# A change to a kernel

A Trainium2 kernel in raw Bass. Each change is traced through the code before it is run; then its result is given, and at the end why.

## The inputs

From the reference program:

~~~python
D_MODEL = 1024
BATCH = 1
SEQ = 1024
DEPTH = 2
DEC_BATCH = 8
DEC_SEQ = 4
PAST_LEN = 256
PAGE_SIZE = 128
N_A_LAYERS = DEPTH // 2
N_B_LAYERS = DEPTH - N_A_LAYERS
POOL_WINDOWS = (2, 4, 8, 16)
N_POOL_GROUPS = len(POOL_WINDOWS)
POOL_GROUP_DIM = D_MODEL // N_POOL_GROUPS
POOL_BUF = max(POOL_WINDOWS) - 1
N_HEADS = 16
HEAD_DIM = D_MODEL // N_HEADS
D_FF = 4 * D_MODEL
Q_BLOCK = 128
EPS = 1e-6
FORGET_BIAS = 4.0
kernel_name = "yoco_pool_fox_decoder_step"
_drawn_inputs = setup_inputs
def setup_inputs(seed: int = 0) -> dict:
    key = jax.random.key(seed)
    ks = jax.random.split(key, 32)
    n_pages = PAST_LEN // PAGE_SIZE
    n_used = DEC_BATCH * n_pages
    n_pool = n_used + n_used // 4
    nrm = lambda k, shp, s: jax.random.normal(k, shp, jnp.float32) * s
    x_prompt = nrm(ks[0], (BATCH, SEQ, D_MODEL), 1.0)
    x_sample = nrm(ks[1], (DEC_BATCH, DEC_SEQ, D_MODEL), 1.0)
    state_pool = nrm(ks[2], (N_A_LAYERS, DEC_BATCH, POOL_BUF, D_MODEL), 1.0)
    cache_k = nrm(ks[3], (n_pool, PAGE_SIZE, N_HEADS, HEAD_DIM), 1.0)
    cache_v = nrm(ks[4], (n_pool, PAGE_SIZE, N_HEADS, HEAD_DIM), 1.0)
    cache_logf = jax.nn.log_sigmoid(FORGET_BIAS + nrm(ks[5], (n_pool, PAGE_SIZE, N_HEADS), 1.0))
    page_table = jax.random.permutation(ks[6], n_pool)[:n_used].reshape(DEC_BATCH, n_pages).astype(jnp.int32)
    g_pool = 1.0 + nrm(ks[7], (N_A_LAYERS, D_MODEL), 0.05)
    w_pool = nrm(ks[8], (N_A_LAYERS, N_POOL_GROUPS, POOL_GROUP_DIM, POOL_GROUP_DIM), POOL_GROUP_DIM ** -0.5)
    pool_scale = 1.0 + nrm(ks[9], (N_A_LAYERS, D_MODEL), 0.1)
    g_attn = 1.0 + nrm(ks[10], (N_B_LAYERS, D_MODEL), 0.05)
    w_q = nrm(ks[11], (N_B_LAYERS, D_MODEL, D_MODEL), D_MODEL ** -0.5)
    g_q = 1.0 + nrm(ks[12], (N_B_LAYERS, HEAD_DIM), 0.05)
    w_o = nrm(ks[13], (N_B_LAYERS, D_MODEL, D_MODEL), D_MODEL ** -0.5)
    g_kv = 1.0 + nrm(ks[14], (D_MODEL,), 0.05)
    w_k = nrm(ks[15], (D_MODEL, D_MODEL), D_MODEL ** -0.5)
    w_v = nrm(ks[16], (D_MODEL, D_MODEL), D_MODEL ** -0.5)
    g_k = 1.0 + nrm(ks[17], (HEAD_DIM,), 0.05)
    w_f = nrm(ks[18], (D_MODEL, N_HEADS), D_MODEL ** -0.5)
    b_f = FORGET_BIAS + nrm(ks[19], (N_HEADS,), 0.1)
    g_mlp = 1.0 + nrm(ks[20], (DEPTH, D_MODEL), 0.05)
    w_up = nrm(ks[21], (DEPTH, D_MODEL, D_FF), D_MODEL ** -0.5)
    w_down = nrm(ks[22], (DEPTH, D_FF, D_MODEL), D_FF ** -0.5)
    return {"x_prompt": x_prompt, "x_sample": x_sample, "state_pool": state_pool,
            "cache_k": cache_k, "cache_v": cache_v, "cache_logf": cache_logf, "page_table": page_table,
            "g_pool": g_pool, "w_pool": w_pool, "pool_scale": pool_scale,
            "g_attn": g_attn, "w_q": w_q, "g_q": g_q, "w_o": w_o,
            "g_kv": g_kv, "w_k": w_k, "w_v": w_v, "g_k": g_k, "w_f": w_f, "b_f": b_f,
            "g_mlp": g_mlp, "w_up": w_up, "w_down": w_down}
def setup_inputs(seed=0):
    import zlib
    import numpy as np
    out = dict(_drawn_inputs(seed))
    spreads = {}
    factors = {'cache_logf': 4.587, 'g_attn': 8.0, 'g_q': 8.0}
    for name, (base, spread) in spreads.items():
        noise = np.random.default_rng([zlib.crc32(name.encode()), seed]).standard_normal(out[name].shape)
        drawn = base * np.exp(spread * noise) if base else spread * noise
        out[name] = __import__('jax').numpy.asarray(drawn.astype(out[name].dtype))
    for name, factor in factors.items():
        out[name] = (out[name] * factor).astype(out[name].dtype)
    return out
~~~

## The kernel

This version passes the check below. Parts that the changes do not touch are left out, as marked.

~~~python
from contextlib import ExitStack
import concourse.bass as bass
from concourse import mybir
F32 = mybir.dt.float32
F32R = mybir.dt.float32r
BF16 = mybir.dt.bfloat16
I32 = mybir.dt.int32
ALU = mybir.AluOpType
ACT = mybir.ActivationFunctionType
AX = mybir.AxisListType.X
P = 128
BIG = 1.0e30
def decoder_step(nc, ins, outs):
    x_prompt, x_sample, state_pool = ins["x_prompt"], ins["x_sample"], ins["state_pool"]
    cache_k, cache_v, cache_logf = ins["cache_k"], ins["cache_v"], ins["cache_logf"]
    page_table = ins["page_table"]
    w_up, w_down = ins["w_up"], ins["w_down"]
    y_p, y_s, st_p, st_s, k_p, v_p, lf_p, k_s, v_s, lf_s = outs
    _, T, D = x_prompt.shape
    NB, TS, _ = x_sample.shape
    BUF = state_pool.shape[2]
    NPOOL, PAGE, NH, HD = cache_k.shape
    F = w_up.shape[2]
    S = NB * TS
    N = T + S
    KT = D // P
    NC = 3
    CH = N // NC
    GT = 4
    NG = F // (GT * P)
    NQ = T // P
    NTT = NQ + 1
    EXT = BUF + TS
    NE = BUF + T + NB * EXT
    NKEY = 2 * PAGE + S
    R = NH * TS
    EPS = 1e-6
    WINDOWS = (2, 4, 8, 16)
    assert PAGE == P and T % 512 == 0 and N % NC == 0 and S == 32 and HD == 64 and NG % 2 == 0
    def chunk(c):
        return slice(c * CH, (c + 1) * CH)
    with ExitStack() as ctx:
        base = (nc.sbuf_base + 31) // 32 * 32
        place = {"at": base}
        def region(nbytes):
            at = place["at"]
            place["at"] = at + (nbytes + 31) // 32 * 32
            return at
        def at(name, shape, dt, offset):
            return nc.alloc_sbuf_tensor_at(name, shape, dt, offset=(offset + 31) // 32 * 32)
        def sb(name, shape, dt):
            size = 4 if dt != BF16 else 2
            for s in shape[1:]:
                size *= s
            return at(name, shape, dt, region(size))
        def sem(name):
            return ctx.enter_context(nc.semaphore(name))
# ... lines 58 to 103 left out
        def att(name, shape, dt=F32):
            nonlocal a
            size = 4 if dt != BF16 else 2
            for s in shape[1:]:
                size *= s
            t = at(name, shape, dt, a)
            a += (size + 31) // 32 * 32
            return t
# ... lines 112 to 118 left out
        after = att("after", [P, 3, NKEY])
# ... lines 120 to 140 left out
        ps = ctx.enter_context(nc.psum_tensor("ps", [P, 8, 512], F32))
        cum_dram = nc.dram_tensor("cum_dram", [2, NH, T], F32, kind="Internal").ap()
        w_in = [sem(f"w_in{i}") for i in range(2)]
        w_split, w_used = sem("w_split"), sem("w_used")
        out_dma = sem("out_dma")
        const_ready, passed = sem("const_ready"), sem("passed")
        n_pool, n_mlp = 2, 2 * NG * GT
        n_of = {"pool": 0, "mlp0": n_pool, "q": n_pool + n_mlp}
        n_of["k"] = n_of["q"] + KT
        n_of["v"] = n_of["k"] + KT
        n_of["o"] = n_of["v"] + KT
        n_of["mlp1"] = n_of["o"] + KT
        pool_view = ins["w_pool"].rearrange("l (b g) (c p) d -> (l b) g p c d", b=2, p=P)
        def wait_past(eng, semaphore, value):
            if not isinstance(value, int) or value > 0:
                eng.wait_ge(semaphore, value)
        def apart(eng):
            eng.sem_inc(passed, 1)
        def weights_in(sp):
            def load(n, par, src, k, dst=None):
                if not isinstance(n, int) or n >= 2:
                    sp.wait_ge(w_split, n * 2 - 2)
                d = w_raw[:, par, :].rearrange("p (k c) -> p k c", k=k) if dst is None else dst
                sp.dma_start(d, src).then_inc(w_in[par], 16)
            for b in range(2):
                sp_wait = b
                for g in range(2):
                    d = w_raw[:, b, g * 512:(g + 1) * 512].rearrange("p (k c) -> p k c", k=2)
                    sp.dma_start(d, pool_view[b, g]).then_inc(w_in[b], 8 * 2)
            def up(l, n, par, u):
                v = w_up[l].rearrange("(k p) (u c) -> u p k c", p=P, c=P)
                load(n, par, v[bass.ds(u, 1)].rearrange("o p k c -> (o p) k c"), KT)
            def down(l, n, par, g, q):
                v = w_down[l].rearrange("(g k p) (q c) -> q g p k c", k=GT, p=P, c=2 * P)[q]
                load(n, par, v[bass.ds(g, 1)].rearrange("o p k c -> (o p) k c"), GT)
            def mlp(l):
                b0 = n_of[f"mlp{l}"]
                for j in range(GT):
                    up(l, b0 + j, j % 2, j)
                def group(g, n):
                    for j in range(GT):
                        up(l, n + j, j % 2, g * GT + (GT + j))
                    for q in range(GT):
                        down(l, n + (GT + q), q % 2, g, q)
                with sp.Fori(0, NG - 1, 1) as g:
                    group(g, g * (2 * GT) + (b0 + GT))
                for q in range(GT):
                    down(l, b0 + 2 * GT * NG - GT + q, q % 2, NG - 1, q)
            def square(name, w):
                v = w.rearrange("(k p) (u c) -> u p k c", p=P, c=P)
                with sp.Fori(0, KT // 2, 1) as i:
                    for j in range(2):
                        load(i * 2 + (n_of[name] + j), j, v[bass.ds(i * 2 + j, 1)].rearrange("o p k c -> (o p) k c"), KT)
            mlp(0)
            square("q", ins["w_q"][0])
            square("k", ins["w_k"])
            square("v", ins["w_v"])
            sample_sp(sp)
            prompt_sp(sp)
            square("o", ins["w_o"][0])
            mlp(1)
        n_blocks = n_of["mlp1"] + n_mlp
        def split_weights(pool, n0, count):
            def one(n, par, k16, first):
                pool.wait_ge(w_in[par], k16)
                if not first:
                    pool.wait_ge(w_used, n - 1)
                    apart(pool)
                pool.tensor_copy(w_hi[:, par, :], w_raw[:, par, :]).then_inc(w_split, 1)
                pool.wait_ge(w_split, n * 2 + 1)
                pool.tensor_tensor(w_lo[:, par, :], w_raw[:, par, :], w_hi[:, par, :].bitcast(F32),
                                   ALU.subtract).then_inc(w_split, 1)
            if n0 == 0:
                for n in range(2):
                    one(n, n, 32, True)
                n0, count = 2, count - 2
            if count:
                with pool.Fori(0, count // 2, 1) as i:
                    for j in range(2):
                        one(i * 2 + (n0 + j), j, i * 16 + (16 * (n0 // 2) + 32), False)
        def products(pe, par, cols, nk, c, bank, x_hi, x_lo, stride=P, off=0):
            for k in range(nk):
                at_ = off + k * stride
                wh, wl = w_hi[:, par, at_:at_ + P], w_lo[:, par, at_:at_ + P]
                for i, (w, x) in enumerate(((wl, x_hi), (wh, x_lo), (wh, x_hi))):
                    last = pe.matmul(ps[:, bank, 0:CH], w, x(k, c), start=(k == 0 and i == 0),
                                     stop=(k == nk - 1 and i == 2))
            return last
        def xh(k, c):
            return xn_hi[:, k, chunk(c)]
        def xl(k, c):
            return xn_lo[:, k, chunk(c)]
        class Norm:
            def __init__(self, name, gain, stats=True, tmp=norm_tmp, plain=False, ready=None, free=None):
                self.ready, self.free = ready, free
                self.name, self.gain, self.stats, self.tmp, self.plain = name, gain, stats, tmp, plain
                (self.sq, self.red, self.sum, self.root, self.rec, self.xn, self.hi, self.lo) = (
                    sem(f"{name}_{s}") if s not in (("xn", "hi", "lo") if plain else () if stats else
                                                    ("sq", "red", "sum", "root", "rec")) else None
                    for s in ("sq", "red", "sum", "root", "rec", "xn", "hi", "lo"))
            def act(self, act):
                def square(c):
                    act.activation(self.tmp[:, c], h[:, :, chunk(c)], ACT.Square).then_inc(self.sq, 1)
                def root(c):
                    act.wait_ge(self.sum, c + 1)
                    act.activation(rms[:, c], ps[:, c, 0:CH], ACT.Sqrt, bias=eps_c[:, 0:1],
                                   scale=1.0 / D).then_inc(self.root, 1)
                def hi(c):
                    act.wait_ge(self.xn, KT * (c + 1))
                    if self.free and c == 0:
                        act.wait_ge(*self.free)
                    act.activation(xn_hi[:, :, chunk(c)], self.tmp[:, c], ACT.Copy).then_inc(self.hi, 1)
                if self.ready:
                    act.wait_ge(*self.ready)
                if self.stats:
                    square(0)
                    square(1)
                    root(0)
                    square(2)
                    root(1)
                    if not self.plain:
                        hi(0)
                    root(2)
                    if not self.plain:
                        hi(1)
                        hi(2)
                else:
                    for c in range(NC):
                        hi(c)
            def pe(self, pe):
                if not self.stats:
                    return
                for c in range(NC):
                    pe.wait_ge(self.red, c + 1)
                    pe.matmul(ps[:, c, 0:CH], ones[:, :], tmp_b[:, c, :], start=True,
                              stop=True).then_inc(self.sum, 1)
            def dve(self, dve, write=None):
                def reduce(c):
                    dve.wait_ge(self.sq, c + 1)
                    dve.tensor_reduce(tmp_b[:, c, :], self.tmp[:, c].rearrange("p k t -> p t k"), AX,
                                      ALU.add).then_inc(self.red, 1)
# ... lines 282 to 298 left out
                    scale(0)
                    reduce(2)
                    scale(1)
                    scale(2)
                else:
                    for c in range(NC):
                        scale(c)
            def pool(self, pool):
                for c in range(NC):
                    pool.wait_ge(self.hi, c + 1)
                    pool.tensor_tensor(xn_lo[:, :, chunk(c)], self.tmp[:, c], xn_hi[:, :, chunk(c)].bitcast(F32),
                                       ALU.subtract).then_inc(self.lo, 1)
        mixed = sem("mixed")
        m_added = [sem("m0_added"), sem("m1_added")]
        o_added = sem("o_added")
        norm_pool = Norm("np", 0, tmp=pool_tmp, plain=True)
        norm_mlp = [Norm("nm0", 2, ready=(mixed, NC * KT)), Norm("nm1", 3, ready=(o_added, NC * KT))]
        norm_q = Norm("nq", 5, ready=(m_added[0], NC * KT * NG))
        norm_kv = Norm("nkv", 4, stats=False, ready=(norm_q.lo, NC), free=(w_used, n_of["k"]))
        class Mlp:
            def __init__(self, l):
                self.l, self.n0, self.norm = l, n_of[f"mlp{l}"], norm_mlp[l]
                name = f"m{l}"
                self.up_full, self.relu, self.sq, self.hi, self.lo = (sem(name + s) for s in ("uf", "re", "sq", "hi", "lo"))
                self.down_full, self.added = sem(name + "df"), m_added[l]
            def pe(self, pe):
                def up(g, first):
                    for j in range(GT):
                        pe.wait_ge(w_split, (g * (4 * GT) + (2 * (self.n0 + j + 1) - 2 * GT)) if not (first and g == 0)
                                   else 2 * (self.n0 + j + 1))
                        for c in range(NC):
                            if first and g == 0 and j == 0:
                                pe.wait_ge(self.norm.lo, c + 1)
                            if j >= 2:
                                pe.wait_ge(self.relu, g * (3 * GT) + (3 * (j - 2) + c + 1))
                            elif first and g == 1:
                                pe.wait_ge(self.relu, 3 * (GT - 2 + j) + c + 1)
                            elif not first:
                                pe.wait_ge(self.added, g * (3 * KT) + (-3 * KT + 3 * (-2 + j) + c + 1))
                            last = products(pe, j % 2, 0, KT, c, NC * (j % 2) + c, xh, xl)
                            last.then_inc(self.up_full, 1)
                        pe.drain().then_inc(w_used, 1)
                def down(g, slot):
                    pe.wait_ge(self.lo, g * (3 * GT) + 3 * GT)
                    for dm in range(KT):
                        par = (dm // 2) % 2
                        if dm % 2 == 0:
                            pe.wait_ge(w_split, nd(g, dm // 2) * 2 + 2)
                        for c in range(NC):
                            if dm < 2:
                                if isinstance(g, int) and g == NG - 1:
                                    pe.wait_ge(self.added, 3 * KT * (NG - 1) - 6 + 3 * dm + c + 1)
                                else:
                                    pe.wait_ge(self.relu, g * (3 * GT) + (3 * GT + 3 * (2 + dm) + c + 1))
                            else:
                                pe.wait_ge(self.added, g * (3 * KT) + (3 * (dm - 2) + c + 1))
                            for k in range(GT):
                                at_ = k * 2 * P + (dm % 2) * P
                                wh, wl = w_hi[:, par, at_:at_ + P], w_lo[:, par, at_:at_ + P]
                                hh, hl = hidden(g, k, c)
                                for i, (w, x) in enumerate(((wl, hh), (wh, hl), (wh, hh))):
                                    last = pe.matmul(ps[:, NC * (dm % 2) + c, 0:CH], w, x,
                                                     start=(k == 0 and i == 0), stop=(k == GT - 1 and i == 2))
                            last.then_inc(self.down_full, 1)
                        if dm % 2 == 1:
                            pe.drain().then_inc(w_used, 1)
                def nd(g, q):
                    if isinstance(g, int):
                        return self.n0 + (2 * GT * (g + 1) + q if g < NG - 1 else 2 * GT * NG - GT + q)
                    return g * (2 * GT) + (self.n0 + 2 * GT + q)
                def hidden(g, k, c):
                    return (hid_hi[:, self.half * GT + k, chunk(c)], hid_lo[:, self.half * GT + k, chunk(c)])
                self.two_a_turn(pe, up, down)
            def two_a_turn(self, eng, up, down):
                up(0, True)
                self.half = 0
                self.uhalf = 1
                up(1, True)
                down(0, 0)
                with eng.Fori(0, (NG - 2) // 2, 1) as i:
                    for odd in range(2):
                        self.uhalf = odd
                        up(i * 2 + (2 + odd), False)
                        self.half = 1 - odd
                        down(i * 2 + (1 + odd), None)
                self.half = (NG - 1) % 2
                down(NG - 1, None)
            def act(self, act):
                def up(g, first):
                    for j in range(GT):
                        for c in range(NC):
                            act.wait_ge(self.up_full, g * (3 * GT) + (3 * j + c + 1))
                            if not (first and g == 0 and j == 0):
                                act.wait_ge(self.sq, g * (3 * GT) + (3 * (j - 1) + c + 1))
                            act.activation(tmp_a[:, c, :], ps[:, NC * (j % 2) + c, 0:CH], ACT.Relu).then_inc(self.relu, 1)
                        for c in range(NC):
                            act.wait_ge(self.sq, g * (3 * GT) + (3 * j + c + 1))
                            act.activation(hid_hi[:, self.uhalf * GT + j, chunk(c)], tmp_b[:, c, :],
                                           ACT.Copy).then_inc(self.hi, 1)
                self.uhalf = 0
                self.two_a_turn(act, up, lambda g, s: None)
            def dve(self, dve):
                def up(g, first):
                    for j in range(GT):
                        for c in range(NC):
                            dve.wait_ge(self.relu, g * (3 * GT) + (3 * j + c + 1))
                            if not (first and g == 0 and j == 0):
                                dve.wait_ge(self.lo, g * (3 * GT) + (3 * (j - 1) + c + 1))
                            dve.tensor_tensor(tmp_b[:, c, :], tmp_a[:, c, :], tmp_a[:, c, :], ALU.mult).then_inc(self.sq, 1)
                        for c in range(NC):
                            dve.wait_ge(self.hi, g * (3 * GT) + (3 * j + c + 1))
                            dve.tensor_tensor(hid_lo[:, self.uhalf * GT + j, chunk(c)], tmp_b[:, c, :],
                                              hid_hi[:, self.uhalf * GT + j, chunk(c)].bitcast(F32),
                                              ALU.subtract).then_inc(self.lo, 1)
                def down(g, slot):
                    for dm in range(KT):
                        for c in range(NC):
                            dve.wait_ge(self.down_full, g * (3 * KT) + (3 * dm + c + 1))
                            if not (isinstance(g, int) and g == 0):
                                dve.wait_ge(self.added, g * (3 * KT) + (3 * dm + c + 1 - 3 * KT))
                            dve.tensor_tensor(h[:, dm, chunk(c)], ps[:, NC * (dm % 2) + c, 0:CH],
                                              h[:, dm, chunk(c)], ALU.add).then_inc(self.added, 1)
                self.uhalf = 0
                self.two_a_turn(dve, up, down)
        mlps = [Mlp(0), Mlp(1)]
        class Proj:
            def __init__(self, name, x_ready, norm=False, store=None, copied=None):
                self.name, self.n0, self.x_ready = name, n_of[name], x_ready
                self.norm, self.store = norm, store
                (self.full, self.copied, self.sq, self.sum, self.root, self.rec, self.done, self.tr, self.ev,
                 self.kept, self.sent) = (sem(f"p{name}_{s}") if self.needs(s) else None for s in
                                     ("full", "cp", "sq", "sum", "root", "rec", "done", "tr", "ev", "kept", "sent"))
                if copied is not None:
                    self.copied = copied
            def needs(self, s):
                return (s == "full" or (s == "cp" and self.name != "o")
                        or (s in ("sq", "sum", "root", "rec", "done") and bool(self.norm))
                        or (s in ("tr", "ev", "sent") and bool(self.store))
                        or (s == "kept" and bool(self.norm) and bool(self.store)))
            def pe(self, pe):
                def main(m, par, first):
                    pe.wait_ge(w_split, m * 2 + (2 * self.n0 + 2))
                    for c in range(NC):
                        if first:
                            if par == 0:
                                pe.wait_ge(*self.x_ready(c))
                        else:
                            pe.wait_ge(self.copied, m * 3 + (c + 1 - 6))
                        last = products(pe, par, 0, KT, c, NC * par + c, xh, xl)
                        last.then_inc(self.full, 1)
                    pe.drain().then_inc(w_used, 1)
                def sums(m, first):
                    if self.norm:
                        for c in range(NC):
                            pe.wait_ge(self.sq, m * 3 + (c + 1))
                            if c == 2:
                                pe.wait_ge(self.root, m * 3 + 1)
                            elif self.store and not first:
                                pe.wait_ge(self.ev, m * 3)
                            elif not self.store and not first:
                                pe.wait_ge(self.root, m * 3)
                            pe.matmul(ps[:, 6 + c % 2, 0:CH], block_ones[:, :], tmp_b[:, c, :], start=True,
                                      stop=True).then_inc(self.sum, 1)
                def turn(m, first):
                    if self.store:
                        for b in range(3):
                            if b == 0:
                                pe.wait_ge(self.done if self.norm else self.copied, m * 3 + 3)
                                if not self.norm and not first:
                                    pe.wait_ge(self.ev, m * 3)
                                if self.norm:
                                    pe.wait_ge(self.root, m * 3 + 3)
                            if b == 2:
                                pe.wait_ge(self.ev, m * 3 + 1)
                            src = tmp_a[:, :, :].rearrange("p c t -> p (c t)")
                            for t in range(4 * b, min(4 * b + 4, NTT)):
                                w = min(P, N - t * P)
                                last = pe.transpose(ps[0:w, 6 + b % 2, (t % 4) * P:(t % 4) * P + P],
                                                    src[:, t * P:t * P + w], ident[:, :])
                            last.then_inc(self.tr, 1)
                def after(m, first):
                    if self.store:
                        turn(m - 1, first)
                        sums(m, False)
                    else:
                        sums(m - 1, first)
                main(0, 0, True)
                if self.store:
                    sums(0, True)
                main(1, 1, True)
                after(1, True)
                with pe.Fori(1, KT // 2, 1) as i:
                    for j in range(2):
                        main(i * 2 + j, j, False)
                        after(i * 2 + j, False)
                if self.store:
                    turn(KT - 1, False)
                else:
                    sums(KT - 1, False)
            def tiles(self, eng, one):
                one(0, 0, True)
                one(1, 1, False)
                with eng.Fori(1, KT // 2, 1) as i:
                    for j in range(2):
                        one(i * 2 + j, j, False)
            def act(self, act):
                def one(m, par, first):
                    for c in range(NC):
                        act.wait_ge(self.full, m * 3 + (c + 1))
                        if first and self.name == "v":
                            act.wait_ge(proj_k.tr, 3 * KT)
                            act.wait_ge(proj_k.kept, KT)
                        if not first:
                            if self.store:
                                act.wait_ge(self.tr, m * 3)
                                if self.norm:
                                    act.wait_ge(self.kept, m)
                            elif self.norm:
                                act.wait_ge(self.done, m * 3 + (c + 1 - 3))
                        act.activation(tmp_a[:, c, :], ps[:, NC * par + c, 0:CH], ACT.Copy).then_inc(self.copied, 1)
                    if self.norm:
                        for c in range(NC):
                            act.wait_ge(self.sum, m * 3 + (c + 1))
                            act.activation(tmp_b[:, c, :], ps[:, 6 + c % 2, 0:CH], ACT.Sqrt, bias=eps_c[:, 0:1],
                                           scale=1.0 / HD).then_inc(self.root, 1)
                    if self.store:
                        for b in range(3):
                            act.wait_ge(self.tr, m * 3 + (b + 1))
                            if b == 0:
                                if not first:
                                    act.wait_ge(self.sent, m * 32)
                                elif self.name == "v":
                                    act.wait_ge(proj_k.sent, 32 * KT)
                                else:
                                    act.wait_ge(st_out, 16 * 2)
                            nt = min(4, NTT - 4 * b)
                            w = P if b < 2 else S
                            act.activation(o_tok[0:w, 4 * b:4 * b + nt, :],
                                           ps[0:w, 6 + b % 2, 0:nt * P].rearrange("p (t c) -> p t c", c=P),
                                           ACT.Copy).then_inc(self.ev, 1)
                        act.wait_ge(self.ev, m * 3 + 3)
                        dst_p, dst_s = self.store
                        act.dma_start(dst_p[bass.ds(m, 1)].rearrange("o p t c -> (o p) t c"),
                                      o_tok[:, 0:NQ, :]).then_inc(self.sent, 16)
                        act.dma_start(dst_s[bass.ds(m, 1)].rearrange("o p c -> (o p) c"),
                                      o_tok[0:S, NQ, :]).then_inc(self.sent, 16)
                self.tiles(act, one)
            def dve(self, dve):
                if not self.norm:
                    return
                gain, out = self.norm
                def one(m, par, first):
                    for c in range(NC):
                        dve.wait_ge(self.copied, m * 3 + (c + 1))
                        if not first:
                            dve.wait_ge(self.done, m * 3)
                        dve.tensor_tensor(tmp_b[:, c, :], tmp_a[:, c, :], tmp_a[:, c, :], ALU.mult).then_inc(self.sq, 1)
                    for c in range(NC):
                        dve.wait_ge(self.root, m * 3 + (c + 1))
                        dve.reciprocal(tmp_b[:, c, :], tmp_b[:, c, :]).then_inc(self.rec, 1)
                        dve.wait_ge(self.rec, m * 3 + (c + 1))
                        o = tmp_a[:, c, :] if self.store else out[:, bass.ds(m, 1), chunk(c)].rearrange("p o t -> p (o t)")
                        dve.scalar_tensor_tensor(o, tmp_a[:, c, :], gain, tmp_b[:, c, :], ALU.mult,
                                                 ALU.mult).then_inc(self.done, 1)
                self.tiles(dve, one)
            def pool(self, pool):
                out = self.norm[1]
                def keep(m):
                    pool.wait_ge(self.done, m * 3 + 3)
                    apart(pool)
                    pool.tensor_copy(out[:, bass.ds(m, 1), :].rearrange("p o t -> p (o t)"),
                                     tmp_a[:, :, :].rearrange("p c t -> p (c t)")).then_inc(self.kept, 1)
                return keep
        def rows(x_p, x_s):
            return (x_p[0].rearrange("(t p) h d -> p t (h d)", p=P).rearrange("p t (m c) -> m p t c", c=P),
                    x_s.rearrange("b t h d -> (b t) (h d)").rearrange("p (m c) -> m p c", c=P))
# ... lines 575 to 598 left out
        def ext_cols(k, kind):
            e = ext[:, k, :] if isinstance(k, int) else ext[:, k[0]:k[1], :]
            if kind == "p":
                return e[..., BUF:BUF + T]
            return e[..., BUF + T:].rearrange("p (b e) -> p b e", e=EXT)[..., BUF:]
        block = ctx.enter_context(nc.Block())
        def sample_pool(pool):
            pool.wait_ge(w_used, n_of["v"] + KT)
            pool.memset(q_bd[:, :], 0.0).then_inc(s_const, 1)
            pool.memset(after[:, :, :], 1.0).then_inc(s_const, 1)
            pool.memset(own[:, :, :, :], 1.0).then_inc(s_const, 1)
            pool.wait_ge(s_const, 3)
            pool.affine_select(out=after[:, 0, 0:P], in_=after[:, 0, 0:P], compare_op=ALU.is_gt, fill=0.0, base=0,
                               pattern=[[-1, P]], channel_multiplier=1).then_inc(s_const, 1)
            pool.memset(after[:, 0, P:NKEY], 0.0).then_inc(s_const, 1)
            pool.affine_select(out=after[:, 1, P:2 * P], in_=after[:, 1, P:2 * P], compare_op=ALU.is_gt, fill=0.0,
                               base=0, pattern=[[-1, P]], channel_multiplier=1).then_inc(s_const, 1)
            pool.memset(after[:, 1, 2 * P:NKEY], 0.0).then_inc(s_const, 1)
            pool.affine_select(out=after[:, 2, 2 * P:NKEY], in_=after[:, 2, 2 * P:NKEY], compare_op=ALU.is_gt,
                               fill=0.0, base=0, pattern=[[-1, S]], channel_multiplier=1).then_inc(s_const, 1)
            flat = own[:, :, :, :]
            pool.affine_select(out=flat, in_=flat, compare_op=ALU.is_ge, fill=0.0, base=0,
                               pattern=[[-TS, NB], [0, NH], [0, TS]], channel_multiplier=1).then_inc(s_const, 1)
            pool.wait_ge(s_const, 9)
            pool.affine_select(out=flat, in_=flat, compare_op=ALU.is_ge, fill=0.0, base=0,
                               pattern=[[TS, NB], [0, NH], [1, TS]], channel_multiplier=-1).then_inc(s_const, 1)
        def sample_sp(sp):
            sp.wait_ge(s_par, 16 * 7)
            sp.wait_ge(w_used, n_of["v"] + KT)
            sp.wait_ge(proj_v.sent, 32 * KT)
            sp.dma_start(v_new[:, :], v_s.rearrange("b t h d -> (b t) (h d)")).then_inc(s_in, 16)
            def sequence(b):
                pages = [sp.value_load(pt_sb[0:1, bass.ds(b * 2 + g, 1)], min_val=0, max_val=NPOOL - 1) for g in range(2)]
                wait_past(sp, s_full, b)
                for g, page in enumerate(pages):
                    sp.dma_start(k_pg[:, g, :], cache_k[bass.ds(page, 1)].rearrange("o p h d -> (o p) (h d)")).then_inc(s_pg, 16)
                    sp.dma_start(lf_pg[:, g, :], cache_logf[bass.ds(page, 1)].rearrange("o p h -> (o p) h")).then_inc(s_pg, 16)
                wait_past(sp, a_full, b)
                for g, page in enumerate(pages):
                    sp.dma_start(v_pg[:, g, :], cache_v[bass.ds(page, 1)].rearrange("o p h d -> (o p) (h d)")).then_inc(s_vg, 16)
# ... lines 639 to 641 left out
        def sample_pe(pe):
            def sequence(b):
# ... lines 644 to 656 left out
                for p in range(KT):
                    pe.matmul(ps[0:R, 4, 0:NKEY], q_bd[:, p * R:(p + 1) * R], kTa[:, p, :], start=(p == 0),
                              stop=False)
                for g in range(2):
                    pe.matmul(ps[0:R, 4, 0:NKEY], lf_pb[:, g, :, :].rearrange("p h t -> p (h t)"), after[:, g, :],
                              start=False, stop=False)
                pe.matmul(ps[0:R, 4, 0:NKEY], lf_new[:, :, :].rearrange("p h t -> p (h t)"), after[0:S, 2, :],
                          start=False, stop=False)
                pe.matmul(ps[0:R, 4, 2 * P:NKEY], neg_b[:, :, :].rearrange("p h t -> p (h t)"), ident[0:S, 0:S],
                          start=False, stop=True).then_inc(s_full, 1)
                pe.wait_ge(s_nrm, b + 1)
                wait_past(pe, p_ev, b * 2)
# ... lines 669 to 688 left out
            def sequence(b):
                for quad in range(4):
                    g, p0 = quad // 2, 4 * (quad % 2)
                    act.wait_ge(k_tr, b * 4 + (quad + 1))
                    act.activation(kTa[:, p0:p0 + 4, g * P:(g + 1) * P],
                                   ps[:, quad, :].rearrange("p (t c) -> p t c", c=P), ACT.Copy).then_inc(k_ev, 1)
                act.wait_ge(s_neg, b + 1)
                wait_past(act, p_tr, b)
                act.activation(p_s[:, :], ps[0:R, 4, 0:NKEY], ACT.Exp, bias=small[0:R, 1:2],
                               accum_out=small[0:R, 2:3]).then_inc(s_exp, 1)
# ... lines 699 to 701 left out
        def sample_dve(dve):
            dve.wait_ge(w_used, n_of["v"] + KT)
            dve.wait_ge(proj_k.kept, KT)
            dve.tensor_copy(kTa[:, :, 2 * P:NKEY], kT[:, :, T:N]).then_inc(s_cc, 1)
# ... lines 706 to 740 left out
        NP = NH // 2
        def pairs(eng, body):
            body(0, False)
            with eng.Fori(1, NP - 1, 1) as r:
                body(r, False)
            body(NP - 1, True)
        def prompt_sp(sp):
# ... lines 748 to 755 left out
            def head(r, e):
                hh = r * 2 + e
                sp.dma_start(q_aug[e][HD:HD + 1, :], cum_dram[0][bass.ds(hh, 1), :]).then_inc(rs[e][0], 16)
                sp.dma_start(k_aug[e][HD + 1:HD + 2, :], cum_dram[1][bass.ds(hh, 1), :]).then_inc(rs[e][0], 16)
            def values(r, e):
                hh = r * 2 + e
                sp.dma_start(v_h[e][:, :, :], vv[bass.ds(hh, 1)].rearrange("o p t d -> (o p) t d")).then_inc(rs[e][1], 16)
# ... lines 763 to 771 left out
        def prompt_pe(pe):
            def body(r, last_pair):
                def score(l):
# ... lines 775 to 786 left out
                    at_ = i * P % 512
                    pe.matmul(ps[:, b + i * P // 512, at_:at_ + P], ident_b[:, :], causal_b[:, :], start=False,
                              stop=True).then_inc(q_full, 1)
                def turn(l):
                    e, i = divmod(l, NQ)
                    pe.wait_ge(q_nrm, r * 16 + (l + 1))
                    for s in range(0, i + 1, 4):
                        wait_past(pe, t_ev, r * 24 + max(0, quads_before(l) + s // 4 - 1))
                        bank = 4 + (quads_before(l) + s // 4) % 2
                        for kb in range(s, min(s + 4, i + 1)):
                            last = pe.transpose(ps[:, bank, (kb - s) * P:(kb - s + 1) * P],
                                                probs[l % 2][:, kb * P:(kb + 1) * P], ident[:, :])
                        last.then_inc(t_full, 1)
                def weigh(e, g):
                    n_av = 2 * e + g
                    pe.wait_ge(t_ev, r * 24 + quads_before(NQ * e + 4 * g + 4))
                    pe.wait_ge([v_in, v_in2][e], r * 16 + 16)
                    wait_past(pe, o_ev, r * 4 + max(0, n_av - 1))
                    for kb in range(4 * g + 4):
                        lo = max(0, kb - 4 * g) * P
                        last = pe.matmul(ps[0:HD, 6 + n_av % 2, lo:512], v_h[e][:, kb, :], probsT[:, kb, lo:512],
                                         start=(kb == 0), stop=(kb == 4 * g + 3))
                    last.then_inc(o_full, 1)
# ... lines 810 to 818 left out
        def quads_before(l):
            return sum((i % NQ) // 4 + 1 for i in range(l))
        def prompt_act(act):
            def body(r, last_pair):
                def exp(l):
                    e, i = divmod(l, NQ)
                    n = (i + 1) * P
                    act.wait_ge(q_neg, r * 16 + (l + 1))
                    wait_past(act, t_full, r * 24 + quads_before(max(0, l - 1)))
                    act.activation(probs[l % 2][:, 0:n],
                                   ps[:, 2 * (l % 2):2 * (l % 2) + 2, :].rearrange("p b n -> p (b n)")[:, 0:n],
                                   ACT.Exp, bias=stat[:, 1, l % 2:l % 2 + 1],
                                   accum_out=stat[:, 2, l % 2:l % 2 + 1]).then_inc(q_exp, 1)
# ... lines 832 to 849 left out
        def prompt_dve(dve):
# ... lines 851 to 858 left out
            def build(r, e, used):
                if used is not None:
                    dve.wait_ge(q_full, used)
                    apart(dve)
                half = slice(HD * e, HD * e + HD)
                dve.tensor_copy(q_aug[e][0:HD, :], qT[half, bass.ds(r, 1), 0:T].rearrange("p o t -> p (o t)")).then_inc(aug, 1)
                dve.tensor_copy(k_aug[e][0:HD, :], kT[half, bass.ds(r, 1), 0:T].rearrange("p o t -> p (o t)")).then_inc(aug, 1)
            build(0, 0, None)
            build(0, 1, None)
            def body(r, last_pair):
# ... lines 869 to 878 left out
                def inv(l):
                    dve.wait_ge(q_exp, r * 16 + (l + 1))
                    wait_past(dve, q_nrm, r * 16 + max(0, l - 1))
                    dve.reciprocal(stat[:, 3, l % 2:l % 2 + 1], stat[:, 2, l % 2:l % 2 + 1]).then_inc(q_rec, 1)
                    n = (l % NQ + 1) * P
                    dve.wait_ge(q_rec, r * 16 + (l + 1))
                    dve.tensor_scalar(probs[l % 2][:, 0:n], probs[l % 2][:, 0:n], stat[:, 3, l % 2:l % 2 + 1], None,
                                      ALU.mult).then_inc(q_nrm, 1)
                def out(e, g):
                    n_av = 2 * e + g
                    dve.wait_ge(o_full, r * 4 + (n_av + 1))
                    apart(dve)
                    dve.tensor_copy(qT[HD * e:HD * e + HD, bass.ds(r, 1), 512 * g:512 * g + 512].rearrange("p o t -> p (o t)"),
                                    ps[0:HD, 6 + n_av % 2, :]).then_inc(o_ev, 1)
# ... lines 893 to 895 left out
                for l in range(2 * NQ):
# ... lines 897 to 900 left out
                    if l % 4 == 3:
                        out(l // NQ, (l % NQ) // 4)
                    if l % NQ == NQ - 1 and not last_pair:
                        build(r + 1, l // NQ, r * 16 + (l + 1))
            pairs(dve, body)
        def prompt_pool(pool):
            pool.wait_ge(a_ev, 2 * NB)
            pool.memset(zero_r[:, :], 0.0).then_inc(a_const, 1)
            pool.tensor_copy(ident_b[:, :], ident[:, :]).then_inc(a_const, 1)
            pool.memset(causal_b[:, :], 0.0).then_inc(a_const, 1)
            pool.wait_ge(a_const, 3)
            pool.affine_select(out=causal_b[:, :], in_=causal_b[:, :], compare_op=ALU.is_ge, fill=-BIG, base=0,
                               pattern=[[-1, P]], channel_multiplier=1).then_inc(a_const, 1)
        def norm_pool_squares(act):
            for n in range(2 * NTT):
# ... lines 916 to 918 left out
                act.activation(h[:, 4 * b:4 * b + 4, t * P:t * P + w],
                               ps[:, n % 4, :].rearrange("p (k c) -> p k c", c=P)[:, :, 0:w], ACT.Copy).then_inc(x_cp, 1)
                if t == 1 and b == 1:
                    act.wait_ge(vec_tr, 1)
                    act.activation(vecs[:, :], ps[:, 4, 0:6 * KT], ACT.Copy).then_inc(vec_cp, 1)
# ... lines 924 to 957 left out
        def _(pool):
            pool.memset(ident[:, :], 0.0).then_inc(const_ready, 1)
            pool.memset(ones[:, :], 1.0).then_inc(const_ready, 1)
            pool.memset(eps_c[:, :], EPS).then_inc(const_ready, 1)
            pool.memset(block_ones[:, :], 0.0).then_inc(const_ready, 1)
            pool.memset(ext[:, :, 0:BUF], 0.0).then_inc(const_ready, 1)
            pool.iota(cnt_i[:, :], pattern=[[1, 16]], base=1, channel_multiplier=0).then_inc(const_ready, 1)
            pool.wait_ge(const_ready, 6)
            pool.memset(block_ones[0:HD, 0:HD], 1.0).then_inc(const_ready, 1)
            pool.wait_ge(const_ready, 7)
            pool.memset(block_ones[HD:P, HD:P], 1.0).then_inc(const_ready, 1)
            pool.wait_ge(const_ready, 8)
            pool.affine_select(out=ident[:, :], in_=ident[:, :], compare_op=ALU.not_equal, fill=1.0, base=0,
                               pattern=[[-1, P]], channel_multiplier=1).then_inc(const_ready, 1)
            split_weights(pool, 0, n_of["mlp0"])
            split_weights(pool, n_of["mlp0"], 2)
            norm_mlp[0].pool(pool)
            split_weights(pool, n_of["mlp0"] + 2, n_mlp - 2)
            split_weights(pool, n_of["q"], 2)
            norm_q.pool(pool)
            split_weights(pool, n_of["q"] + 2, KT - 2)
            norm_kv.pool(pool)
            keep = proj_k.pool(pool)
            def k_block(i, j, n, k16, m):
                pool.wait_ge(w_in[j], k16)
                pool.wait_ge(w_used, n - 1)
                apart(pool)
                pool.tensor_copy(w_hi[:, j, :], w_raw[:, j, :]).then_inc(w_split, 1)
                pool.wait_ge(w_split, n * 2 + 1)
                pool.tensor_tensor(w_lo[:, j, :], w_raw[:, j, :], w_hi[:, j, :].bitcast(F32),
                                   ALU.subtract).then_inc(w_split, 1)
                if m is not None:
                    keep(m)
            n0 = n_of["k"]
            for j in range(2):
                k_block(0, j, n0 + j, 16 * ((n0 + j) // 2 + 1) + 16, None)
            pool.wait_ge(f_dve, 5)
            with pool.Fori(1, KT // 2, 1) as i:
                for j in range(2):
                    k_block(i, j, i * 2 + (n0 + j), i * 16 + (16 * (n0 // 2) + 32), i * 2 + (j - 2))
            split_weights(pool, n_of["v"], 2)
            keep(KT - 2)
            keep(KT - 1)
            split_weights(pool, n_of["v"] + 2, KT - 2)
            sample_pool(pool)
            prompt_pool(pool)
            split_weights(pool, n_of["o"], KT)
            split_weights(pool, n_of["mlp1"], 2)
            norm_mlp[1].pool(pool)
            split_weights(pool, n_of["mlp1"] + 2, n_mlp - 2)
        @block.tensor
        def _(pe):
            pe.wait_ge(const_ready, 9)
            for t in range(NTT):
                w = P if t < NQ else S
                pe.wait_ge(s_x[t % 2], 16 * (t // 2 + 1))
                for b in range(2):
                    n = 2 * t + b
                    if n >= 4:
                        pe.wait_ge(x_cp, n - 3)
                    for k in range(4):
                        last = pe.transpose(ps[:, n % 4, k * P:k * P + w],
                                            x_tok[0:w, t % 2, (4 * b + k) * P:(4 * b + k + 1) * P], ident[0:w, 0:w])
                    last.then_inc(x_tr, 1)
                if t == 1:
                    pe.wait_ge(s_vec, 96)
                    pe.transpose(ps[:, 4, 0:6 * KT], vec_rows[:, :], ident[0:6 * KT, 0:6 * KT]).then_inc(vec_tr, 1)
                    pe.wait_ge(s_pre, 16)
                    for b in range(2):
                        for k in range(4):
                            last = pe.transpose(ps[:, 5 + b, k * P:k * P + NB * BUF],
                                                pre_tok[:, (4 * b + k) * P:(4 * b + k + 1) * P],
                                                ident[0:NB * BUF, 0:NB * BUF])
                        last.then_inc(pre_tr, 1)
            pe.wait_ge(x_cp, 2 * NTT)
            norm_pool.pe(pe)
            pe.wait_ge(st_cp, 1)
            pe.wait_ge(zeroed, KT)
            for b in range(2):
                for k in range(4):
                    last = pe.transpose(ps[0:BUF + S, 6 + b, k * P:(k + 1) * P], st_cols[:, 4 * b + k, :], ident[:, :])
                last.then_inc(st_tr, 1)
            for half in range(2):
                pe.wait_ge(w_split, 2 * half + 2)
                for gg in range(2):
                    g = 2 * half + gg
                    pe.wait_ge(pool_lo, g + 1)
                    for dt in range(2):
                        m = 2 * g + dt
                        for c in range(NC):
                            if m >= 2:
                                pe.wait_ge(mixed, 3 * (m - 2) + c + 1)
                            last = products(pe, half, 0, 2, c, NC * (m % 2) + c,
                                            lambda k, c: xn_hi[:, 2 * g + k, chunk(c)],
                                            lambda k, c: xn_lo[:, 2 * g + k, chunk(c)],
                                            stride=2 * P, off=512 * gg + P * dt)
                            last.then_inc(mix_full, 1)
                pe.drain().then_inc(w_used, 1)
            norm_mlp[0].pe(pe)
            mlps[0].pe(pe)
# ... lines 1058 to 1143 left out
        def _(dve):
# ... lines 1145 to 1172 left out
            for g, w in enumerate(WINDOWS):
# ... lines 1174 to 1176 left out
                for j in range(steps):
                    dst = win[(g + 1 + steps - 1 - j) % 2]
                    lo = 2 * sh - 1
                    dve.wait_ge(win_done, n_win)
                    if j == 0 and g:
                        dve.wait_ge(pool_lo, g)
                    dve.tensor_tensor(dst[:, :, lo:NE], src[:, :, lo:NE], src[:, :, lo - sh:NE - sh],
# ... lines 1184 to 1240 left out
            for c in range(NC):
                dve.wait_ge(o_split_hi, c + 1)
                dve.tensor_tensor(xn_lo[:, :, chunk(c)], qT[:, :, chunk(c)], xn_hi[:, :, chunk(c)].bitcast(F32),
                                  ALU.subtract).then_inc(o_split_lo, 1)
            def add_o(m, par, first):
                for c in range(NC):
                    dve.wait_ge(proj_o.full, m * 3 + (c + 1))
                    hm = h[:, bass.ds(m, 1), chunk(c)].rearrange("p o t -> p (o t)")
                    dve.tensor_tensor(hm, ps[:, NC * par + c, 0:CH], hm, ALU.add).then_inc(o_added, 1)
            proj_o.tiles(dve, add_o)
            norm_mlp[1].dve(dve)
            mlps[1].dve(dve)
_INS = ["x_prompt", "x_sample", "state_pool", "cache_k", "cache_v", "cache_logf", "page_table", "g_pool", "w_pool",
        "pool_scale", "g_attn", "w_q", "g_q", "w_o", "g_kv", "w_k", "w_v", "g_k", "w_f", "b_f", "g_mlp", "w_up", "w_down"]
def kernel(**inputs):
# ... lines 1256 to 1258 left out
    from concourse.bass_utils import run_bass_kernel_spmd as _run
    nc = _bacc.Bacc("TRN2", target_bir_lowering=False, num_devices=1, dynamic_dma_scratch_size=8192)
    arrays, ins = {}, {}
    for name in _INS:
        a = _np.ascontiguousarray(inputs[name])
        arrays[f"in_{name}"] = a
        ins[name] = nc.dram_tensor(f"in_{name}", a.shape, _mybir.dt.from_np(a.dtype), kind="ExternalInput").ap()
# ... lines 1266 to 1271 left out
    outs = [nc.dram_tensor(f"out_{i}", s, _mybir.dt.float32, kind="ExternalOutput").ap() for i, s in enumerate(shapes)]
# ... lines 1273 to 1276 left out
~~~

## The check

Each version is built for the chip and then run in the instruction-level simulator with its race detector on. The run must end, and the outputs must be finite and agree with the reference within bounds. A version can fail by a data race, a semaphore race, a deadlock, NaN or inf, wrong values, a read of memory that it has not written, or a refusal by the build. The simulator fills memory that was never written with NaN and refuses most reads of bytes that still belong to an earlier tile.

## Change 1, to the kernel above

~~~diff
--- before.py
+++ after.py
@@ -218,13 +218,15 @@
                 with pool.Fori(0, count // 2, 1) as i:
                     for j in range(2):
                         one(i * 2 + (n0 + j), j, i * 16 + (16 * (n0 // 2) + 32), False)
-        def products(pe, par, cols, nk, c, bank, x_hi, x_lo, stride=P, off=0):
+        def products(pe, par, cols, nk, c, bank, x_hi, x_lo, stride=P, off=0, frees=False):
             for k in range(nk):
                 at_ = off + k * stride
                 wh, wl = w_hi[:, par, at_:at_ + P], w_lo[:, par, at_:at_ + P]
                 for i, (w, x) in enumerate(((wl, x_hi), (wh, x_lo), (wh, x_hi))):
                     last = pe.matmul(ps[:, bank, 0:CH], w, x(k, c), start=(k == 0 and i == 0),
                                      stop=(k == nk - 1 and i == 2))
+                    if frees and k == 0 and i == 0:
+                        last.then_inc(w_used, 1)
             return last
         def xh(k, c):
             return xn_hi[:, k, chunk(c)]
@@ -335,9 +337,9 @@
                                 pe.wait_ge(self.relu, 3 * (GT - 2 + j) + c + 1)
                             elif not first:
                                 pe.wait_ge(self.added, g * (3 * KT) + (-3 * KT + 3 * (-2 + j) + c + 1))
-                            last = products(pe, j % 2, 0, KT, c, NC * (j % 2) + c, xh, xl)
+                            last = products(pe, j % 2, 0, KT, c, NC * (j % 2) + c, xh, xl,
+                                            frees=(c == 0 and not (first and g == 0 and j == 0)))
                             last.then_inc(self.up_full, 1)
-                        pe.drain().then_inc(w_used, 1)
                 def down(g, slot):
                     pe.wait_ge(self.lo, g * (3 * GT) + 3 * GT)
                     for dm in range(KT):
@@ -359,9 +361,9 @@
                                 for i, (w, x) in enumerate(((wl, hh), (wh, hl), (wh, hh))):
                                     last = pe.matmul(ps[:, NC * (dm % 2) + c, 0:CH], w, x,
                                                      start=(k == 0 and i == 0), stop=(k == GT - 1 and i == 2))
+                                    if dm % 2 == 0 and c == 0 and k == 0 and i == 0:
+                                        last.then_inc(w_used, 1)
                             last.then_inc(self.down_full, 1)
-                        if dm % 2 == 1:
-                            pe.drain().then_inc(w_used, 1)
                 def nd(g, q):
                     if isinstance(g, int):
                         return self.n0 + (2 * GT * (g + 1) + q if g < NG - 1 else 2 * GT * NG - GT + q)
@@ -369,6 +371,7 @@
                 def hidden(g, k, c):
                     return (hid_hi[:, self.half * GT + k, chunk(c)], hid_lo[:, self.half * GT + k, chunk(c)])
                 self.two_a_turn(pe, up, down)
+                pe.drain().then_inc(w_used, 1)
             def two_a_turn(self, eng, up, down):
                 up(0, True)
                 self.half = 0
@@ -444,9 +447,9 @@
                                 pe.wait_ge(*self.x_ready(c))
                         else:
                             pe.wait_ge(self.copied, m * 3 + (c + 1 - 6))
-                        last = products(pe, par, 0, KT, c, NC * par + c, xh, xl)
+                        last = products(pe, par, 0, KT, c, NC * par + c, xh, xl,
+                                        frees=(c == 0 and not (first and par == 0)))
                         last.then_inc(self.full, 1)
-                    pe.drain().then_inc(w_used, 1)
                 def sums(m, first):
                     if self.norm:
                         for c in range(NC):
@@ -491,6 +494,7 @@
                     for j in range(2):
                         main(i * 2 + j, j, False)
                         after(i * 2 + j, False)
+                pe.drain().then_inc(w_used, 1)
                 if self.store:
                     turn(KT - 1, False)
                 else:
~~~

### Trace

**Step 1. The diff, hunk by hunk.**
- `products`: new `frees` argument. When it is set, the matmul with `k == 0 and i == 0` increments `w_used`.
- `Mlp.pe.up`: `frees` is set on c == 0 of every block except the very first of the MLP. The per-block drain with `w_used` is removed.
- `Mlp.pe.down`: the first matmul of each even dm increments `w_used`. The drain on odd dm is removed.
- End of `Mlp.pe`: one drain increments `w_used`.
- `Proj.pe.main`: `frees` on c == 0 except block 0. The drain is removed.
- `Proj.pe`, after the `Fori`: one drain increments `w_used`, before the last `turn` or `sums`.

No buffer, bank or shape changes. Only `w_used` timing changes, and it guards `w_hi` and `w_lo` [par].

**Step 2. What does a `w_used` value mean now?** Formerly value v meant blocks 0..v-1 had drained. Now the first matmul of block b raises it to b. The Trainium skill's TensorE page says matmuls start and complete in program order, with only LDWEIGHTS pulled ahead. Completion of block b's first matmul therefore implies that every matmul of block b-1 is complete, and each of those had consumed its weights. The Pool wait is `pool.wait_ge(w_used, n - 1)` before overwriting the parity of block n-2. Value n-1 means blocks 0..n-2 are done, so the protection of the bytes still holds.

**Step 3. Do the totals agree?** With D = 1024, F = 4096, GT = 4: KT = 8, NG = 8, n_mlp = 64. Pool mixing gives 2 drains, so `w_used` = 2.
- MLP 0: 32 up blocks give 31 increments, 32 down blocks give 32, and the final drain gives 1, so 64. `w_used` = 66 = `n_of["q"]`.
- Each projection: 7 matmul increments plus 1 drain = 8. So q ends at 74, k at 82, v at 90, the bases of the following sections.

All increments come from one engine in order, and no matmul carries both `w_used` and a `full` increment, since the last one has k = 7 (or 3) and i = 2. The counts close.

**Step 4. MLP 0: does the later release create a cycle?** Pool splits blocks 2 and 3 on `w_used` >= 1 and >= 2, both from the mixing drains. Block 4 needs 3, which comes from block 3's first matmul. Block 3 needs its own split (done) and `norm_mlp[0].lo`, produced by `norm_mlp[0].pool(pool)` ahead of block 4's split. In a middle group, the split of n waits for block n-1's first matmul, whose other waits are `relu`, `added` and `lo`. The printed ACT and DVE bodies feed those without Pool. At the tail, down(7) block 65 begins, giving 65, and the drain gives 66. Pool's q0 split (n = 66) needs 65 and q1 (n = 67) needs 66. No cycle.

**Step 5. Projection q.** q has no `store`. Split 68 needs 67, from `main(1)`'s first matmul; the PE runs `main(0)` then `main(1)`, and `norm_q.pool` is ahead of split 68. The end drain now sits after the `Fori`, whose last body is `main(7)`, `after(7)` = `sums(6)`. That needs `sq` and `root` from DVE and ACT, whose printed waits are `full`, `copied`, `done`, `sum`, `root` and `rec`. The drain then brings 74. `norm_kv`'s `free=(w_used, 74)` is met, and Pool reaches k_block 75 (needs 74) afterwards. No cycle.

**Step 6. Projection k, first and middle trips.** k has both norm and store: Pool calls `proj_k.pool(pool)` and its `kept` and `sent` are waited on. n0 = 74.
- k_block 74 needs 73 (q7's first matmul); 75 needs 74 (q's drain).
- i = 1, j = 0: block 76 needs 75, from k `main(1)`. The PE reaches it after `sums(0)`, which needs ACT tile 0, whose first trip has no `kept` wait. Then keep(0).
- i = 1, j = 1: block 77 needs 76, from `main(2)`'s first matmul, which follows `turn(0)` and `sums(1)`. `sums(1)` waits `sq` >= 4, so DVE needs `copied` >= 4, and ACT tile 1 has `act.wait_ge(self.kept, m)` with m = 1. keep(0) has already run. Then keep(1).
- i = 3, j = 1: block 81 needs 80, from `main(6)`, after `sums(5)`, needing `kept` >= 5. Keeps 0..4 have run. Then keep(5).

The chain holds with no spare keep. `pool.wait_ge(f_dve, 5)` depends on omitted lines and is left aside.

**Step 7. Projection k, the end.** Pool next runs `split_weights(pool, n_of["v"], 2)` with n0 = 82, and only afterwards `keep(KT - 2)` and `keep(KT - 1)`.
- v0, n = 82: waits `w_used` >= 81, from k `main(7)`'s first matmul. It follows `turn(5)` and `sums(6)`, which need `kept` >= 6: keeps 0..5, done. This passes.
- v1, n = 83: waits `w_used` >= 82. Question: who supplies 82? After `main(7)`'s first matmul the value is 81. No later matmul of `main(7)` increments it. The only remaining source in k is the new drain, after the `Fori`.
- Before that drain, the last loop body executes `after(7, False)`, that is `turn(6)` then `sums(7, False)`.
- `sums(7)` starts with `pe.wait_ge(self.sq, m * 3 + (c + 1))` = 22. DVE tile 7 must first pass `dve.wait_ge(self.copied, 22)`.
- ACT tile 7, before its first copy, runs `act.wait_ge(self.tr, 21)` and `act.wait_ge(self.kept, 7)`.
- `kept` is 6. The seventh increment is keep(6) = `keep(KT - 2)`, placed after the v1 split on the same Pool stream.

The cycle is: Pool at `w_used` >= 82 -> PE drain -> PE at `sq` >= 22 -> DVE at `copied` >= 22 -> ACT at `kept` >= 7 -> Pool's keep(6), behind its own wait. In the old code the drain at the end of `main(7)` came before `after(7)`, so 82 arrived without `sums(7)`. Nothing in the printed lines breaks the cycle, and no timing avoids it.

**Step 8. Could the omitted PE lines raise `w_used` in between?** The wait inside `sums(7)` blocks the PE stream itself, so any increment written after `proj_k.pe` is unreachable. An extra one before it would contradict the totals of step 3, where `n_of["v"] + KT` = 90 and `free` = 74 match exactly. This closes against a rescue.

**Step 9. Remaining places.** v has no norm, so its `after` is only `turn(m - 1)` with `copied` and `ev`; no Pool keep is involved. o has neither: no `sums` work. MLP 1 repeats step 4. None is reached, since the stop comes at the end of k.

**Step 10. Weighing.** The early release is sound for the data by in-order matmul completion, so no data race is seen before k ends. The increments come from one ordered engine, so no semaphore race is seen. The misplaced closing drain of k produces a five-link wait cycle on every schedule. The forecast is a hang at v's second weight block.

Verdict before the run: it deadlocks (chance of passing: 3 in 100).

### Result

The version deadlocked.

~~~text
DeadlockException: Deadlock detected!
simulate(): machine quiescent with 6 timeline(s) still parked — deadlock:
  Core 0: PL waits for PE, PE waits for DVE, DVE waits for ACT, ACT waits for PL.
  The program has branches, so an instruction said to be still to come may never run.
  Core 0: PL is stuck at I-1007 (EventSemaphore, just before kernel.py:209): w_used (Sem103) is 81 and must be >= 82. PE I-4823 (Matmult, kernel.py:226) adds 1 on each pass of its loop, and PE is stuck in that loop at I-5041; 42 more instructions would add to it.
  Core 0: PE is stuck at I-5041 (EventSemaphore, just before kernel.py:463): pk_sq (Sem164) is 21 and must be >= 22. DVE I-12470 (TensorTensor, kernel.py:559) adds 1 on each pass of its loop, and DVE is stuck in that loop at I-12500; 5 more instructions would add to it.
  Core 0: DVE is stuck at I-12500 (EventSemaphore, just before kernel.py:559): pk_cp (Sem163) is 21 and must be >= 22. ACT I-10112 (Activation, kernel.py:522) adds 1 on each pass of its loop, and ACT is stuck in that loop at I-10156; 5 more instructions would add to it.
  Core 0: ACT is stuck at I-10156 (Activation, kernel.py:522): pk_kept (Sem171) is 6 and must be >= 7. PL I-1015 (TensorCopy, kernel.py:573) would add 1, but comes 6 instructions after I-1007, where PL is stuck; 1 more instruction would add to it.
  Core 0: SP is stuck at I-14148 (FusedRegOps, just before kernel.py:164): w_split (Sem102) is 166 and must be >= 168. PL I-1002 (TensorCopy, kernel.py:209) adds 1 on each pass of its loop, and PL is stuck in that loop at I-1007; 19 more instructions would add to it.
~~~

## Trying a fix

Step 7 found it: PL's `w_used` of 81 against 82, PE's `pk_sq` 21 against 22, DVE's `pk_cp` 21 against 22 and ACT's `pk_kept` 6 against 7 are its cycle. The repair can let `keep(KT - 2)` run before `v`'s second split; both closing drains and early releases can stay.

~~~diff
--- before.py
+++ after.py
@@ -1000,6 +1000,6 @@
                 for j in range(2):
                     k_block(i, j, i * 2 + (n0 + j), i * 16 + (16 * (n0 // 2) + 32), i * 2 + (j - 2))
+            keep(KT - 2)
             split_weights(pool, n_of["v"], 2)
-            keep(KT - 2)
             keep(KT - 1)
             split_weights(pool, n_of["v"] + 2, KT - 2)
~~~

`keep(6)` waits for `done` >= 21, which rests on `sums(6)`, before `main(7)`, and on no block of `v`. `kept` 7 then frees ACT tile 7, `sums(7)` and the drain that supplies 82. `keep(7)` still follows the split; it needs `done` 24, and no step before that needs `kept` 8. Counts and space are unchanged. The remaining risk is a fault in `v`, `o` or MLP 1, never reached before, where left-out lines take part. Chance of passing: 88 in 100.

The patched version passed the check.

The run confirms that `keep(KT - 2)` ahead of the split breaks the cycle, and that `v`, `o` and MLP 1 pass with the early releases, though the patched version was not run on a chip. The patch cures the fault and keeps the whole change. It gives up the chance to split `v`'s first block before `keep(KT - 2)`. By the printed code, peeling the last trip, with the drain between `main` and `after`, would mend the PE side instead; it was not run.

## Why change 1 failed

Each engine runs its stream in order, so a wait that stands ahead of the increment it depends on, through whatever chain of engines, can never be met. The rule follows from the code and the message. Before the change, the drain inside `main` stood ahead of `after` in every trip and protected these lines. A chip would hang too: the Trainium skill's page on debugging hangs names an unsatisfiable set of semaphore waits as a usual cause.

The trace in hindsight. The forecast was right. Step 7 decided it: it derived the four blocked waits from the code and placed the missing increment in keep(6). The totals of step 3 recount correctly: 2, 66, 74, 82, 90. Step 8 argued around omitted PE lines from those totals, and the message supports it, since PE was parked inside `sums`. Step 6 set aside `f_dve` on left-out lines, and the run got past it. Step 9 is wrong that no Pool keep is involved in `v`: the first ACT tile of `v` runs `act.wait_ge(proj_k.kept, KT)`, so the `copied` wait of `turn(0)` rests on `keep(KT - 1)`. That wait closes no cycle in the patched version, since `keep(KT - 1)` needs nothing of `v` except its first two splits, which come before it on Pool. The claim of step 2, that the early release of the weight buffers is safe, is not tested to the end by the deadlocked run. It is tested by the patched version, which keeps these releases, in the simulator only.

To carry over. When a release is moved later in its engine's stream, list every wait that the engine now meets before it; for a move from inside a loop body to after the loop, begin with the last trip. Then check that no engine needed for those waits is itself waiting for that release earlier in its own stream.
